# A change to a kernel

A Trainium2 kernel in raw Bass. Each change is traced through the code before it is run; then its result is given, and at the end why.

## The inputs

From the reference program:

~~~python
D_MODEL = 1024
BATCH = 1
SEQ = 512
DEPTH = 2
DEC_BATCH = 8
DEC_SEQ = 1
PAST_LEN = 256
PAGE_SIZE = 128
N_A = DEPTH // 2
N_B = DEPTH - N_A
HEAD_DIM = 64
N_HEADS = D_MODEL // (2 * HEAD_DIM)
QK_DIM = N_HEADS * 2 * HEAD_DIM
V_DIM = N_HEADS * 2 * HEAD_DIM
D_FF = ((8 * D_MODEL // 3 + 255) // 256) * 256
CONV_WIDTH = 31
ROPE_THETA = 10000.0
Q_BLOCK = 128
EPS = 1e-6
LAMBDA_STD = 0.1
kernel_name = "yoco_conformer_diffattn_step"
_drawn_inputs = setup_inputs
def setup_inputs(seed: int = 0) -> dict:
    key = jax.random.key(seed)
    ks = jax.random.split(key, 32)
    n_pages = PAST_LEN // PAGE_SIZE
    n_pool = (DEC_BATCH * n_pages * 5) // 4
    f32 = jnp.float32
    nrm = lambda k, shape, s: jax.random.normal(k, shape, f32) * s
    gain = lambda k, shape: 1.0 + 0.02 * jax.random.normal(k, shape, f32)
    page_table = jax.random.permutation(ks[5], n_pool)[:DEC_BATCH * n_pages]
    page_table = page_table.reshape(DEC_BATCH, n_pages).astype(jnp.int32)
    return {
        "x_prompt": nrm(ks[0], (BATCH, SEQ, D_MODEL), 1.0),
        "x_sample": nrm(ks[1], (DEC_BATCH, DEC_SEQ, D_MODEL), 1.0),
        "state_conv": nrm(ks[2], (N_A, DEC_BATCH, CONV_WIDTH - 1, D_MODEL), 0.5),
        "cache_k": nrm(ks[3], (n_pool, PAGE_SIZE, N_HEADS, 2 * HEAD_DIM), 1.0),
        "cache_v": nrm(ks[4], (n_pool, PAGE_SIZE, N_HEADS, 2 * HEAD_DIM), 1.0),
        "page_table": page_table,
        "norm_ffn": gain(ks[6], (DEPTH, 2, D_MODEL)),
        "ffn_w_in": nrm(ks[7], (DEPTH, 2, D_MODEL, 2 * D_FF), D_MODEL ** -0.5),
        "ffn_w_out": nrm(ks[8], (DEPTH, 2, D_FF, D_MODEL), D_FF ** -0.5),
        "norm_mix": gain(ks[9], (DEPTH, D_MODEL)),
        "conv_w_in": nrm(ks[10], (N_A, D_MODEL, 2 * D_MODEL), D_MODEL ** -0.5),
        "conv_b_in": nrm(ks[11], (N_A, 2 * D_MODEL), 0.02),
        "conv_dw": nrm(ks[12], (N_A, CONV_WIDTH, D_MODEL), CONV_WIDTH ** -0.5),
        "conv_dw_b": nrm(ks[13], (N_A, D_MODEL), 0.02),
        "conv_ln_g": gain(ks[14], (N_A, D_MODEL)),
        "conv_ln_b": nrm(ks[15], (N_A, D_MODEL), 0.02),
        "conv_w_out": nrm(ks[16], (N_A, D_MODEL, D_MODEL), D_MODEL ** -0.5),
        "conv_b_out": nrm(ks[17], (N_A, D_MODEL), 0.02),
        "kv_norm": gain(ks[18], (D_MODEL,)),
        "w_kv": nrm(ks[19], (D_MODEL, QK_DIM + V_DIM), D_MODEL ** -0.5),
        "w_q": nrm(ks[20], (N_B, D_MODEL, QK_DIM), D_MODEL ** -0.5),
        "lambda_q1": nrm(ks[21], (N_B, HEAD_DIM), LAMBDA_STD),
        "lambda_k1": nrm(ks[22], (N_B, HEAD_DIM), LAMBDA_STD),
        "lambda_q2": nrm(ks[23], (N_B, HEAD_DIM), LAMBDA_STD),
        "lambda_k2": nrm(ks[24], (N_B, HEAD_DIM), LAMBDA_STD),
        "subln_g": gain(ks[25], (N_B, 2 * HEAD_DIM)),
        "w_o": nrm(ks[26], (N_B, V_DIM, D_MODEL), V_DIM ** -0.5),
        "norm_final": gain(ks[27], (D_MODEL,)),
    }
def setup_inputs(seed=0):
    import zlib
    import numpy as np
    out = dict(_drawn_inputs(seed))
    spreads = {}
    factors = {'norm_ffn': 3.76,
     'norm_mix': 2.667,
     'conv_b_in': 2.754,
     'conv_ln_g': 3.259,
     'conv_ln_b': 2.867,
     'kv_norm': 2.906,
     'lambda_q1': 4.077,
     'lambda_k1': 6.874,
     'subln_g': 41.346,
     'norm_final': 9.702,
     'conv_b_out': 5.392}
    for name, (base, spread) in spreads.items():
        noise = np.random.default_rng([zlib.crc32(name.encode()), seed]).standard_normal(out[name].shape)
        drawn = base * np.exp(spread * noise) if base else spread * noise
        out[name] = __import__('jax').numpy.asarray(drawn.astype(out[name].dtype))
    for name, factor in factors.items():
        out[name] = (out[name] * factor).astype(out[name].dtype)
    return out
~~~

## The kernel

This version passes the check below. Parts that the changes do not touch are left out, as marked.

~~~python
import math
from contextlib import ExitStack
import numpy as np
import concourse.bass as bass
from concourse import mybir
from concourse.alu_op_type import AluOpType as ALU
F32 = mybir.dt.float32
F32R = mybir.dt.float32r
BF16 = mybir.dt.bfloat16
I32 = mybir.dt.int32
ACT = mybir.ActivationFunctionType
AX = mybir.AxisListType
P = 128
D = 1024
KD = D // P
SEQ = 512
NS = 8
T = SEQ + NS
HALF = T // 2
# ... lines 20 to 23 left out
CW = 31
# ... lines 25 to 30 left out
LAM_INIT = 0.8 - 0.6 * math.exp(-0.3 * 1)
# ... lines 32 to 35 left out
PAIRS = KD // 2
ITEMS = 7
GW = 2 * P
NEG = -1.0e30
# ... lines 40 to 47 left out
C_ID, C_ROT, C_MASK, C_PAIR, C_EVEN, C_ODD = 0, P, 2 * P, 3 * P, 3 * P + HD, 3 * P + HD + 1
NCST = C_ODD + 1
# ... lines 50 to 52 left out
STEPS_OF = (B11, B21, T3, N2, N1, T4, B22)
# ... lines 54 to 58 left out
    def __init__(self, kind, tiles, chunks, weights, f=0, part=0):
        self.kind, self.tiles, self.chunks, self.weights, self.f, self.part = kind, tiles, chunks, weights, f, part
        self.groups = PARTS[part] // 2 if kind == "up" else chunks // 4
        self.items = ITEMS * self.groups if kind == "up" else chunks
        self.final = kind in ("conv_out", "o") or kind == "down" and part == len(PARTS) - 1
        self.chunk0 = self.unit0 = self.pair0 = self.h0 = self.group0 = self.set = self.next = self.prev = None
# ... lines 65 to 80 left out
        made = []
        for part, n in enumerate(PARTS):
# ... lines 83 to 85 left out
    phases = (ffn(0) + [Phase("conv_in", KD, 2 * KD, pair(c_in[0])), Phase("conv_out", KD, KD, square(c_out[0]))]
              + ffn(1) + [Phase("k", KD, KD, square(w_kv[:, 0:D])), Phase("v", KD, KD, square(w_kv[:, D:2 * D]))]
              + ffn(2) + [Phase("q", KD, KD, square(w_q[0])), Phase("o", KD, KD, square(w_o[0]))] + ffn(3))
    item = unit = pairs = h = sets = group = 0
    for ph in phases:
        ph.chunk0, ph.unit0, ph.pair0, ph.h0, ph.group0 = item, unit, pairs, h, group
# ... lines 92 to 101 left out
        if ph.kind in ("conv_in", "k", "q") or ph.kind == "up" and ph.part == 0:
            ph.set = sets
            sets += 1
        elif ph.kind in ("v", "up"):
# ... lines 106 to 109 left out
def trunk(nc, xT, vec_d, cst_d, rope_d, lam_d, stateT, state, cache_k, cache_v, pages, w_in, w_out, c_in, c_out,
          w_kv, w_q, w_o, y_d, conv_d, new_state_d, k_d, v_d, vs_d):
    q_dram = nc.dram_tensor("q_dram", (NS, D), F32, kind="Internal").ap()
    phases = plan(w_in, w_out, c_in, c_out, w_kv, w_q, w_o)
    KIND = {}
    for ph in phases:
        KIND.setdefault(ph.kind, []).append(ph)
    last_phase = phases[-1]
    with ExitStack() as ctx:
        def sb(name, shape, dt=F32):
            return ctx.enter_context(nc.sbuf_tensor(name, shape, dt))
        def sem(name):
            return ctx.enter_context(nc.semaphore(name))
# ... lines 123 to 134 left out
        h_hi = place("h_hi", [P, KF, T], F32R)
        h_lo = place("h_lo", [P, KF, T], F32R)
# ... lines 137 to 140 left out
        rstd = place("rstd", [P, T])
        acc = place("acc", [P, T])
        sq = place("sq", [P, 2, T])
        t_gate = place("t_gate", [P, 2, T])
        t_act = place("t_act", [P, 2, T])
        t_out = place("t_out", [P, 2, T])
        vec = place("vec", [P, NVEC])
        cst = place("cst", [P, NCST])
        ones_d = place("ones_d", [P, P])
        ident_b = place("ident_b", [P, P], BF16)
        mask_b = place("mask_b", [P, P], BF16)
# ... lines 152 to 154 left out
        sub_g = place("sub_g", [P, 1])
        lam_s = place("lam_s", [1, 8])
# ... lines 157 to 172 left out
        XG, HH, HL = where["xg_hi"][0], where["h_hi"][0], where["h_lo"][0]
        room = MIX * T * 4
        def over(base, size, items):
            made, at = [], base
            for name, shape in items:
                made.append(place(name, shape, at=at))
                at = where[name][1]
            assert at <= base + size, (items, at - base - size)
            return made
        lam_row, lam_prod = over(XG + 60320, 2080, [("lam_row", [1, 4, HD]), ("lam_prod", [1, 2, HD])])
# ... lines 183 to 201 left out
        class Room:
            def __init__(self, name, combos_at, raw_at, up_at, hi_at, lo_at):
# ... lines 204 to 210 left out
                self.h_lo = put("hs_lo", [P, KD, T], lo_at, F32R)
        low = Room("low", 0, 79040, 103616, 62400, 108160)
# ... lines 213 to 218 stand in the diff
        K_SLOTS = [page[:, i, :] for i in range(4)]
        V_FIRST = [page[:, 4, :], page[:, 5, :], spare[:, 0, :], spare[:, 1, :], page_4[:, :]]
        V_ALL = K_SLOTS + V_FIRST
        BATCH = NS // 2
        ps_all = ctx.enter_context(nc.psum_tensor("ps_all", [P, 8, 512], F32))
# ... lines 224 to 230 stand in the diff
        s1_added, s2_added, s3_added, s4_added = ([sem(f"s{k}_added{i}") for i in range(2)] for k in range(1, 5))
        p1_copied, taken, gate_made, h_made = sem("p1_copied"), sem("taken"), sem("gate_made"), sem("h_made")
# ... lines 233 to 235 left out
        weights_ready = sem("weights_ready")
        chunk_used = sem("chunk_used")
        drained = sem("drained")
        act_done = sem("act_done")
        h_hi_made = sem("h_hi_made")
        h_ready = sem("h_ready")
        xg_hi_made = sem("xg_hi_made")
        xg_ready = sem("xg_ready")
# ... lines 244 to 249 left out
        rstd_made = sem("rstd_made")
        inputs = sem("inputs")
        in_rope = [sem("in_rope_k"), sem("in_rope_q")]
        const_done = sem("const_done")
        mask_made = sem("mask_made")
        lam_step = sem("lam_step")
# ... lines 256 to 260 left out
        v_copied = sem("v_copied")
        vs_copied = sem("vs_copied")
        k_out, kv_out = sem("k_out"), sem("kv_out")
        out_done = sem("out_done")
# ... lines 265 to 275 left out
        x_in = [sem(f"x_in{i}") for i in range(4)]
# ... lines 277 to 312 left out
        N_IN = 16 * 3
        N_K_OUT, N_KV_OUT = 16 * KD, 16 * (KD + 1)
        N_OUT = 16 * (KD + 2)
        block = ctx.enter_context(nc.Block())
# ... lines 317 to 323 left out
        W11, S1, W22, S3, W12 = range(5)
        BLOCK_OF = (W11, W12, S3, W11, S1, W22, W12)
        FREED_BY = {S3: 2, S1: 4, W22: 5, W11: 6, W12: 6}
        raw_loads = []
        filled = [0] * 10
        need = [0] * 10
        landed = {}
        for ph in phases:
# ... lines 332 to 349 stand in the diff
            return raw[:, s, 0:width] if s < 4 else rooms[ph.f].raw[:, s - 4, 0:width]
        def adds_of(ph, g):
            second = in_second(ph, g)
# ... lines 353 to 356 left out
        def sums_of(ph, g, i):
            return ITEMS * (ph.group0 + g) + TAKEN_BY[i]
# ... lines 359 to 364 stand in the diff
            return vec[:, at:at + 1]
# ... lines 366 to 370 left out
        SET_AFTER = {("down", 0): 1, ("conv_out", 0): 2, ("down", 1): 3, ("down", 2): 5, ("o", 0): 6, ("down", 3): None}
        READY_BEFORE = {}
        COPIED_BEFORE = {}
        ready = copied = 0
# ... lines 375 to 378 left out
        SUMS_BEFORE = {("down", 0): KD, ("conv_out", 0): 2 * KD, ("down", 1): 3 * KD, ("down", 2): 4 * KD,
# ... lines 380 to 386 stand in the diff
        Q0 = KIND["q"][0].unit0
# ... lines 388 to 415 left out
        def fresh(ph):
            return ph.kind in ("conv_in", "k", "q") or ph.kind == "up" and ph.part == 0 and ph.f != 2
        def store_pairs(engine, half, pairs):
            cols = slice(half * HALF, (half + 1) * HALF)
            for i in pairs:
                engine.wait_ge(final_done[half], 2 * i + 2)
                engine.dma_start(y_d[:, 2 * i:2 * i + 2, cols], x[:, 2 * i:2 * i + 2, cols]).then_inc(out_done, 16)
# ... lines 423 to 434 stand in the diff
                sp.dma_start(past[m % 4], stateT[:, m]).then_inc(in_past, 16)
# ... lines 436 to 447 left out
            def load_v_page(i):
# ... lines 449 to 451 left out
                if before is not None:
                    sp.wait_ge(v_page_used, before + 1)
                sp.dma_start(V_ALL[slot], page_of(i, cache_v)).then_inc(v_page_full[slot], 16)
            first = phases[0]
# ... lines 456 to 464 stand in the diff
            load(first, 3)
            load(first, 4)
            for m in range(4):
                load_past(m)
            for ph in phases:
# ... lines 470 to 488 left out
                else:
                    if ph.kind == "up" and ph.part == 0 and ph.f == 1:
                        sp.wait_ge(h_ready, ph.h0)
# ... lines 492 to 499 stand in the diff
                            load_past(m)
            store_pairs(sp, 0, range(KD // 2))
            store_pairs(sp, 1, (1, 3))
            sp.wait_ge(k_out, N_K_OUT)
            sp.wait_ge(kv_out, N_KV_OUT)
# ... lines 505 to 510 stand in the diff
                tiles = tiles or range(ph.tiles)
                pe.wait_ge(weights_ready, n + 1)
                if c < 2 and ph.prev.kind == "up":
                    last = ph.prev.groups - 1
                    pe.wait_ge(taken, sums_of(ph.prev, last, 4 if c else 5 if last % 2 == 0 else 3))
                elif u >= 2:
                    pe.wait_ge(drained, u - 1)
                opening = (c == 0 or c == 1 and ph.kind == "conv_out") and ph.kind != "v"
                for k in tiles:
                    if k in between:
# ... lines 521 to 527 stand in the diff
                        hi, lo, ready = h_hi[:, MIX + k], h_lo[:, MIX + k], (o_lo_made, HEADS + 1 if 1 in halves else k + 1)
                    else:
                        hi, lo, ready = xg_hi[:, k], xg_lo[:, k], (xg_ready, READY_BEFORE[ph.set] + k + 1)
                    if opening or ph.kind == "o" and c < 2:
                        pe.wait_ge(*ready)
                    for i, (w, m) in enumerate(((w_hi, hi), (w_hi, lo), (w_lo, hi))):
                        for s in halves:
                            mm = nc.tensor.matmul(unit[slot][:, s, :], w[:, ring, k * P:(k + 1) * P],
                                                  m[:, s * HALF:(s + 1) * HALF], start=k == 0 and i == 0,
                                                  stop=k == ph.tiles - 1 and i == 2)
                if halves[-1] == 1 and tiles[-1] == ph.tiles - 1:
                    mm.then_inc(chunk_used, 1)
                elif ph is last_phase and c == KD - 1:
                    mm.then_inc(half_used, 1)
            def product(ph, g, i, q, pairs=range(PAIRS)):
                n, room = ph.chunk0 + ITEMS * g + i, rooms[ph.f]
                bank, ring = bank_of(g, i) + q, n % RING
                if pairs[0] == 0 and q == 0:
# ... lines 546 to 549 left out
                    elif i < 4 and g:
# ... lines 551 to 556 stand in the diff
                    if g == 0 and ph.part == 0:
                        pe.wait_ge(xg_ready, READY_BEFORE[ph.set] + j + 1 + (SEGMENT_OF[i] if j == PAIRS - 1 else 0))
                    hi, lo = room.x_hi[:, j, STEPS_OF[i], :], room.x_lo[:, j, STEPS_OF[i], :]
# ... lines 560 to 596 left out
            def variance(sums, free, stat):
                if not free:
                    pe.wait_ge(const_done, 3)
                pe.wait_ge(summed, sums)
                if free:
                    pe.wait_ge(*free)
                for s in range(2):
                    mm = nc.tensor.matmul(stat[:, s, :], ones_d[:, :], acc[:, s * HALF:(s + 1) * HALF], start=True, stop=True)
                mm.then_inc(var_done, 1)
# ... lines 606 to 759 left out
            for ph in phases:
# ... lines 761 to 769 left out
                def up():
                    for g in range(ph.groups):
                        if g == 0 and ph.part == 0:
# ... lines 773 to 778 left out
# ... lines 779 to 804 stand in the diff
                        elif ph.kind == "o" and c < 2:
                            chunk(ph, c, halves=(1,))
# ... lines 807 to 832 left out
        def _(act):
            def round_hi(n):
                item = items[n]
                ph, width = item.ph, (item.ph.tiles if item.ph.kind != "up" else KD) * P
                if item.i is None:
                    s, full = landed[n]
                    src = raw_of(ph, s, width)
                    act.wait_ge(raw_full[s], full)
                else:
                    g, second = item.group - ph.group0, in_second(ph, item.group - ph.group0)
                    src = block_of(ph, g, BLOCK_OF[item.i])
                    if item.i in (0, 1, 5):
                        s, full = landed[item.group, BLOCK_OF[item.i]]
                        act.wait_ge(raw_full[s], full)
                    else:
                        act.wait_ge({2: s3_added, 3: s2_added, 4: s1_added, 6: s4_added}[item.i][second], adds_of(ph, g))
                if n >= RING:
                    act.wait_ge(chunk_used, n - RING + 1)
                nc.scalar.activation(w_hi[:, n % RING, 0:width], src, ACT.Copy).then_inc(hi_made, 1)
            def step(n):
                if n + 2 < len(items):
                    round_hi(n + 2)
# ... lines 855 to 869 stand in the diff
                    copy_x(s, m)
                    if m % 2:
                        combos_hi(s, j, 0, 7, 4, 2)
                elif m % 2 == 0:
                    copy_x(s, m)
                    combos_hi(s, j, *SEGMENTS[0], 0, 1)
                else:
                    copy_x(s, m)
                    combos_hi(s, j, *SEGMENTS[1], 0, 2)
                    combos_hi(s, j, *SEGMENTS[2], 2, 2)
                    combos_hi(s, j, *SEGMENTS[3], 3, 2)
                    combos_hi(s, j, *SEGMENTS[4], 4, 2)
# ... lines 882 to 892 left out
            def first_square(m):
                if m >= 3:
                    act.wait_ge(summed, m - 1)
                nc.scalar.activation(sq[:, m % 2, :] if m else acc[:, :], x[:, m, :], ACT.Square).then_inc(squared, 1)
# ... lines 897 to 921 stand in the diff
                        act.wait_ge(v_turned, KD)
# ... lines 923 to 949 stand in the diff
                    act.wait_ge(half_added, half + 1)
                    nc.scalar.activation(sq[:, 1, cols], x[:, KD - 1, cols], ACT.Square).then_inc(half_squared, 1)
# ... lines 952 to 955 left out
            def residual(ph):
# ... lines 957 to 964 left out
                for m in range(KD):
                    final = m == KD - 1
                    if final and ph is last_phase:
# ... lines 968 to 975 stand in the diff
                    else:
                        act.wait_ge(drained, ph.unit0 + m + 1)
                    if s in (2, 6):
                        if m == 0 and s == 2:
                            act.wait_ge(out_done, 16 * 2)
                        pair_hi(s, m)
# ... lines 982 to 989 stand in the diff
                    nc.scalar.activation(t_act[:, q, :], t_gate[:, q, :], ACT.Sigmoid, bias=col("b_in", KD + 2 * g + q)
                                         ).then_inc(act_done, 1)
# ... lines 992 to 1163 left out
        def _(dve):
# ... lines 1165 to 1170 left out
            def split_lo(n):
                item = items[n]
                ph, width = item.ph, (item.ph.tiles if item.ph.kind != "up" else KD) * P
                if item.i is None:
                    src = raw_of(ph, landed[n][0], width)
                else:
                    src = block_of(ph, item.group - ph.group0, BLOCK_OF[item.i])
                dve.wait_ge(hi_made, n + 1)
                nc.vector.tensor_tensor(w_lo[:, n % RING, 0:width], src, w_hi[:, n % RING, 0:width], ALU.subtract
                                        ).then_inc(weights_ready, 1)
            def step(n):
                if n + 2 < len(items):
                    split_lo(n + 2)
            def ahead(ph, g, c):
# ... lines 1185 to 1191 stand in the diff
                    i = nc.vector.tensor_tensor(st[:, T3, :], st[:, B22, :], st[:, B12, :], ALU.subtract)
                elif what == N2:
                    dve.wait_ge(x_summed, done + 1)
                    i = nc.vector.scalar_tensor_tensor(st[:, N2, :], st[:, N1, :], -1.0, st[:, B22, :], ALU.mult, ALU.subtract)
                else:
                    dve.wait_ge(x_summed, done + 3)
                    i = nc.vector.scalar_tensor_tensor(st[:, T4, :], st[:, N2, :], -1.0, st[:, B21, :], ALU.mult, ALU.subtract)
                i.then_inc(x_summed, 1)
# ... lines 1200 to 1206 stand in the diff
                if m % 2 == 0:
                    combine_x(s, j, N1)
# ... lines 1209 to 1220 stand in the diff
                        combos_lo(s, j, *SEGMENTS[i], PAIRS + i)
            def x_lo(s, m):
                dve.wait_ge(xg_hi_made, READY_BEFORE[s] + m + 1)
                nc.vector.scalar_tensor_tensor(at(xg_lo, m), at(x, m), gain(s, m), at(xg_hi, m), ALU.mult, ALU.subtract
                                               ).then_inc(xg_ready, 1)
            def rms(stat):
                made[0] += 1
                dve.wait_ge(rooted, made[0])
                link(nc.vector.scalar_tensor_tensor(halves(acc[:, :]), stat, EPS, halves(rstd[:, :]), ALU.add, ALU.mult))
                link(nc.vector.scalar_tensor_tensor(acc[:, :], acc[:, :], -0.5, rstd[:, :], ALU.mult, ALU.mult))
                nc.vector.scalar_tensor_tensor(rstd[:, :], acc[:, :], 1.5, rstd[:, :], ALU.add, ALU.mult).then_inc(rstd_made, 1)
                dve.wait_ge(rstd_made, made[0])
# ... lines 1233 to 1235 left out
            def first_sum(m):
                dve.wait_ge(squared, m + 1)
# ... lines 1238 to 1261 stand in the diff
                nc.vector.scalar_tensor_tensor(pairco[:, :], cst[:, C_ODD:C_ODD + 1], neglam[:, :], cst[:, C_EVEN:C_EVEN + 1],
# ... lines 1263 to 1271 left out
            def up(ph):
# ... lines 1273 to 1290 left out
                def up_first(g):
                    add(g, 6, room.up[:, :, first], room.up[:, :, first], 5, 5)
# ... lines 1293 to 1343 stand in the diff
                    dve.wait_ge(chunk_used, ph.chunk0 + ph.chunks)
# ... lines 1345 to 1356 left out
                    nc.vector.scalar_tensor_tensor(x[:, m, cols], x[:, m, cols], col("final", m), r, ALU.mult, ALU.mult
                                                   ).then_inc(final_done[half], 1)
            def residual(ph):
                key = (ph.kind, ph.f)
                s = SET_AFTER[key]
                for m in range(KD):
                    n = ph.chunk0 + m
                    if ph is last_phase and m == KD - 1:
# ... lines 1365 to 1372 stand in the diff
                        scaled(tm, m % 2).then_inc(drained, 1)
# ... lines 1374 to 1379 left out
                        nc.vector.tensor_tensor(halves(xm), unit[m % 2], halves(xm), ALU.add).then_inc(drained, 1)
# ... lines 1381 to 1388 stand in the diff
                    if m == KD - 1:
# ... lines 1390 to 1393 left out
                        sums = SUMS_BEFORE[key] + KD
# ... lines 1395 to 1401 stand in the diff
                        x_lo(s, m)
# ... lines 1403 to 1426 left out
                def gate(g, q):
                    dve.wait_ge(chunk_used, ph.chunk0 + 4 * g + 2 * q + 1)
                    scaled(t_gate[:, q, :], 0).then_inc(drained, 1)
                    ahead(ph, g, 2 * q)
# ... lines 1431 to 1512 left out
                    attention(ph, sine)
# ... lines 1514 to 1519 stand in the diff
# ... lines 1520 to 1825 left out
    cst = np.concatenate([np.eye(P, dtype=f32), rot, np.where(i[None, :] > i[:, None], NEG, 0.0).astype(f32),
                          (i[:, None] // 2 == np.arange(HD)[None, :]).astype(f32),
                          (i[:, None] % 2 == 0).astype(f32), (i[:, None] % 2 == 1).astype(f32)], axis=1)
# ... lines 1829 to 1862 left out
~~~

## The check

Each version is built for the chip and then run in the instruction-level simulator with its race detector on. The run must end, and the outputs must be finite and agree with the reference within bounds. A version can fail by a data race, a semaphore race, a deadlock, NaN or inf, wrong values, a read of memory that it has not written, or a refusal by the build. The simulator fills memory that was never written with NaN and refuses most reads of bytes that still belong to an earlier tile. The race detector takes semaphore waits and drains, with what follows from them, as order. Queue order serves between TensorE's matmuls and transposes, except in the row-tile case below; on another engine it does not order a compute instruction's write after an earlier compute instruction's read, whatever the distance. It also counts as data races, when nothing orders them, two engines on one PSUM bank and 32-partition quadrant, reads included; two matmuls from different row tiles of one tiling mode into one bank and quadrant; and two Pool instructions in which different Q7 cores both read or both write the same 16 partitions, the cores being counted from each operand's start partition. A wait on an engine's compute instruction covers its earlier compute instructions. Most reads of SBUF or PSUM bytes last written under another tensor's name are refused, padding included.

## Change 1, to the kernel above

~~~diff
--- before.py
+++ after.py
@@ -213,6 +213,10 @@
         high = Room("high", 66560, 0, 24576, 33280, 49920)
         rooms = (low, low, high, low)
         stage, = over(where["t_act"][0], 4 * T * 4, [("stage", [P, 8, HALF])])
+        stage_2, = over(XG + 108160, KD * T * 4, [("stage_2", [P, 8, HALF])])
+        w12_first, = over(XG + 62464, KD * P * 4, [("w12_first", [P, KD * P])])
+        def stage_of(s, j):
+            return stage_2 if s == 0 and j % 2 else stage
         own, dec_o, dec_sq, dec_n, z_dec = over(where["sq"][0], T * 4, [
             (n, [P, HD]) for n in ("own", "dec_o", "dec_sq", "dec_n")] + [("z_dec", [P, NS, HEADS, 2])])
         at_dec = [place("at_dec0", [P, NS * HD], at=where["acc"][0]), place("at_dec1", [P, NS * HD], at=where["sq"][0] + T * 4)]
@@ -224,7 +228,7 @@
         unit = [ps_all[:, 2 * s:2 * s + 2, 0:HALF] for s in range(2)]
         ps_stat = ps_all[:, 4:6, 0:HALF]
         ps_rot = ps_all[:, 6:8, 0:HALF]
-        ps_stat_up = ps_all[:, 6:8, 0:HALF]
+        ps_stat_up = ps_all[:, 0:2, 0:HALF]
         def halves(ap):
             return ap.rearrange("p (a b) -> p a b", a=2)
         raw_full = [sem(f"raw_full{s}") for s in range(10)]
@@ -332,18 +336,18 @@
             of_phase = []
             for g in range(ph.groups if ph.kind == "up" else 0):
                 first_in = ph.group0 + g == 0 or ph.kind == "up" and ph.f == 2 and ph.part == 0 and g == 0
-                for blk in (W11, S3, S1, W22, W12) if first_in else (S3, S1, W22, W11, W12):
+                for blk in (W11, W12, S3, S1, W22) if first_in else (S3, S1, W22, W11, W12):
                     s = blk + 5 * in_second(ph, g)
                     filled[s] += 16
                     landed[ph.group0 + g, blk] = (s, filled[s])
                     a, b = {W11: (0, 0), W12: (0, 1), W22: (1, 1), S1: (1, 0), S3: (1, 0)}[blk]
-                    of_phase.append((s, need[s], ph.weights(g, a, b)))
+                    of_phase.append((s, need[s], ph.weights(g, a, b), g, blk))
                     need[s] = ph.chunk0 + ITEMS * g + FREED_BY[blk] + 1
             for c in range(ph.chunks):
                 s = c % 4
                 filled[s] += 16
                 landed[ph.chunk0 + c] = (s, filled[s])
-                of_phase.append((s, need[s], ph.weights(c)))
+                of_phase.append((s, need[s], ph.weights(c), None, None))
                 need[s] = ph.chunk0 + c + 1
             raw_loads.append(of_phase)
         def raw_of(ph, s, width=KD * P):
@@ -359,6 +363,8 @@
         def ffn_of(s):
             return {0: 0, 2: 1, 4: 2, 6: 3}[s]
         def block_of(ph, g, block):
+            if ph.f == 2 and ph.part == 0 and g == 0 and block == W12:
+                return w12_first[:, :]
             return raw_of(ph, block + 5 * in_second(ph, g))
         def col(name, i):
             at = VEC[name] + i
@@ -380,7 +386,7 @@
                        ("o", 0): 5 * KD, ("down", 3): 6 * KD}
         SQUARES_BEFORE = {key: n + KD * (key != ("down", 0)) for key, n in SUMS_BEFORE.items()}
         MID_DVE = 10
-        EARLY = 5
+        EARLY = 7
         FFN_GROUPS = sum(PARTS) // 2
         LN_DIRECT = 4
         ln_sq = [tile[:, i, :] for tile in (sq, t_out, t_gate, t_act) for i in range(2)]
@@ -423,12 +429,13 @@
         @block.sync
         def _(sp):
             def load(ph, n):
-                s, after, block = raw_loads[phases.index(ph)][n]
+                s, after, source, g, block = raw_loads[phases.index(ph)][n]
                 if after:
                     sp.wait_ge(weights_ready, after)
-                width = GW if ph.kind == "up" else P
-                sp.dma_start(raw_of(ph, s, ph.tiles * P if ph.kind != "up" else KD * P).rearrange("p (k c) -> p k c", c=width),
-                             block).then_inc(raw_full[s], 16)
+                if ph.kind == "up":
+                    sp.dma_start(block_of(ph, g, block).rearrange("p (k c) -> p k c", c=GW), source).then_inc(raw_full[s], 16)
+                else:
+                    sp.dma_start(raw_of(ph, s, ph.tiles * P).rearrange("p (k c) -> p k c", c=P), source).then_inc(raw_full[s], 16)
             def load_past(m):
                 if m >= 4:
                     sp.wait_ge(state_added, m - 3)
@@ -456,9 +463,8 @@
             sp.dma_start(vec[:, :], vec_d).then_inc(vec_in, 16)
             for i in range(PAIRS):
                 sp.dma_start(x[:, 2 * i:2 * i + 2, :], xT[:, 2 * i:2 * i + 2, :]).then_inc(x_in[i], 16)
-                if i < 2:
+                if i < 3:
                     load(first, i)
-            load(first, 2)
             sp.dma_start(cst[:, :], cst_d).then_inc(inputs, 16)
             sp.dma_start(lam_row[0:1, :, :], lam_d).then_inc(inputs, 16)
             sp.dma_start(pages_s[0:1, :], pages).then_inc(inputs, 16)
@@ -492,8 +498,6 @@
                     if ph.kind == "up" and ph.part == 0 and ph.f == 3:
                         sp.wait_ge(chunk_used, ph.prev.chunk0 + 1)
                     for c in range(5 if ph is first else 0, n):
-                        if ph.kind == "up" and ph.part == 0 and ph.f == 2 and c == 4:
-                            sp.wait_ge(chunk_used, ph.chunk0)
                         load(ph, c)
                     if ph.kind == "up" and ph.part == 1 and ph.f == 0:
                         for m in range(4, KD):
@@ -505,6 +509,7 @@
             sp.wait_ge(out_done, N_OUT)
         @block.tensor
         def _(pe):
+            pe.wait_ge(const_done, 3)
             def chunk(ph, c, between=(), tiles=None, halves=(0, 1)):
                 n, u, slot = ph.chunk0 + c, ph.unit0 + c, c % 2
                 ring = n % RING
@@ -521,7 +526,7 @@
                         between[k]()
                     if ph.kind == "down":
                         room = rooms[ph.f]
-                        hi, lo, ready = room.h_hi[:, k], room.h_lo[:, k], (h_ready, ph.h0 - ph.tiles + k + 1)
+                        hi, lo, ready = room.h_hi[:, k], room.h_lo[:, k], (h_ready, ph.h0 - ph.tiles + k // 2 * 2 + 2)
                     elif ph.kind == "conv_out":
                         hi, lo, ready = h_hi[:, MIX + k], h_lo[:, MIX + k], (h_ready, ph.h0 - KD + k + 1)
                     elif ph.kind == "o":
@@ -551,6 +556,8 @@
                         pe.wait_ge(taken, sums_of(ph, g - 1, (5, 4, 6, 5)[i]) if i else sums_of(ph, g - 1, 3))
                     elif i == 5:
                         pe.wait_ge(p1_copied, ph.group0 + g + 1)
+                        if g == 0 and fresh(ph):
+                            pe.wait_ge(rstd_made, made + 1)
                     elif i in (4, 6):
                         pe.wait_ge(taken, sums_of(ph, g, 1 if i == 4 else 2))
                 for j in pairs:
@@ -779,26 +786,31 @@
                             for i in range(2):
                                 for q in range(2):
                                     product(ph, g, i, q, late)
-                            if fresh(ph):
-                                variance(sums, (rstd_made, made) if made else None, ps_stat_up)
                         else:
                             for i in range(2):
                                 for q in range(2):
                                     product(ph, g, i, q)
                         for i in range(2, ITEMS):
-                            if i == 3 and g == 0 and ph.part == 0:
-                                pe.wait_ge(rstd_made, made + fresh(ph))
-                                if ph.f == 2:
-                                    pe.wait_ge(v_copied, KD)
+                            if i == 3 and g == 0 and fresh(ph):
+                                variance(sums, (p1_copied, ph.group0 + 1), ps_stat_up)
+                            elif i == 3 and g == 0 and ph.part == 0:
+                                pe.wait_ge(v_copied, KD)
                             for q in range(2):
                                 product(ph, g, i, q)
+                def down_ramp():
+                    early, late = range(ph.tiles - 2), range(ph.tiles - 2, ph.tiles)
+                    for tiles in (early, late):
+                        for c in range(2):
+                            chunk(ph, c, tiles=tiles)
                 def plain():
                     for c in range(ph.chunks):
                         if ph is last_phase and c == KD - 1:
                             for half in range(2):
                                 chunk(ph, c, {3: lambda: last_variance(sums + KD, 0)} if half else (), halves=(half,))
-                        elif ph.kind == "conv_out" and c < 2:
-                            if c == 0:
+                        elif ph.kind in ("conv_out", "down") and c < 2:
+                            if c == 0 and ph.kind == "down":
+                                down_ramp()
+                            elif c == 0:
                                 ramp()
                         elif c == 0 and fresh(ph):
                             chunk(ph, c, {EARLY: lambda: variance(sums, (rstd_made, made), ps_stat)})
@@ -855,15 +867,17 @@
             def ahead(ph, g, c):
                 step(ph.chunk0 + 4 * g + c)
             def copy_x(s, m):
-                if m % 2 == 0 and m:
-                    act.wait_ge(xg_ready, READY_BEFORE[s] + m // 2)
+                stage, apart = stage_of(s, m // 2), 2 if s == 0 else 1
+                if m % 2 == 0 and m >= 2 * apart:
+                    act.wait_ge(xg_ready, READY_BEFORE[s] + m // 2 - apart + 1)
                 to = stage[:, B11:B11 + 2, :] if m % 2 == 0 else stage[:, B21:B21 + 2, :]
                 nc.scalar.activation(to, halves(x[:, m, :]), ACT.Copy, scale=gain(s, m)).then_inc(x_copied, 1)
             def combos_hi(s, j, first, end, sums, copies):
                 act.wait_ge(x_copied, COPIED_BEFORE[s] + 2 * j + copies)
                 if sums:
                     act.wait_ge(x_summed, 2 * COPIED_BEFORE[s] + 4 * j + sums)
-                nc.scalar.activation(rooms[ffn_of(s)].x_hi[:, j, first:end, :], stage[:, first:end, :], ACT.Copy).then_inc(xg_hi_made, 1)
+                nc.scalar.activation(rooms[ffn_of(s)].x_hi[:, j, first:end, :], stage_of(s, j)[:, first:end, :], ACT.Copy
+                                     ).then_inc(xg_hi_made, 1)
             def pair_hi(s, m):
                 j = m // 2
                 if j < PAIRS - 1:
@@ -897,25 +911,37 @@
             act.wait_ge(const_done, 3)
             load_log_exp()
             act.wait_ge(vec_in, 16)
-            for m in range(KD):
-                if m % 2 == 0:
-                    act.wait_ge(x_in[m // 2], 16)
-                pair_hi(0, m)
-                if m == 1:
-                    round_hi(0)
+            act.wait_ge(x_in[0], 16)
+            copy_x(0, 0)
+            copy_x(0, 1)
+            act.wait_ge(x_in[1], 16)
+            copy_x(0, 2)
+            copy_x(0, 3)
+            combos_hi(0, 0, 0, 7, 4, 2)
+            round_hi(0)
+            combos_hi(0, 1, 0, 7, 4, 2)
+            act.wait_ge(x_in[2], 16)
+            pair_hi(0, 4)
+            pair_hi(0, 5)
             round_hi(1)
-            for m in range(KD):
-                first_square(m)
-            act.wait_ge(inputs, N_IN)
-            nc.scalar.activation(ident_b[:, :], cst[:, C_ID:C_ID + P], ACT.Copy).then_inc(mask_made, 1)
-            nc.scalar.activation(mask_b[:, :], cst[:, C_MASK:C_MASK + P], ACT.Copy).then_inc(mask_made, 1)
-            act.wait_ge(lam_step, 2)
-            nc.scalar.activation(lam_s[0:1, 2:4], lam_s[0:1, 0:2], ACT.Exp).then_inc(lam_step, 1)
-            act.dma_start(new_state_d, state[:, 1:CW - 1, :]).then_inc(out_done, 16)
+            act.wait_ge(x_in[3], 16)
+            pair_hi(0, 6)
+            pair_hi(0, 7)
+            def first_work(i):
+                if i < 2:
+                    for m in range(4 * i, 4 * i + 4):
+                        first_square(m)
+                elif i == 2:
+                    act.wait_ge(inputs, N_IN)
+                    nc.scalar.activation(ident_b[:, :], cst[:, C_ID:C_ID + P], ACT.Copy).then_inc(mask_made, 1)
+                    nc.scalar.activation(mask_b[:, :], cst[:, C_MASK:C_MASK + P], ACT.Copy).then_inc(mask_made, 1)
+                    act.wait_ge(lam_step, 2)
+                    nc.scalar.activation(lam_s[0:1, 2:4], lam_s[0:1, 0:2], ACT.Exp).then_inc(lam_step, 1)
+                    act.dma_start(new_state_d, state[:, 1:CW - 1, :]).then_inc(out_done, 16)
             def up(ph):
                 def copy_p1(g):
                     act.wait_ge(chunk_used, ph.chunk0 + ITEMS * g + 1)
-                    act.wait_ge(gate_made, ph.group0 + g)
+                    act.wait_ge(gate_made, 2 * (ph.group0 + g))
                     if g == 0 and ph.part:
                         act.wait_ge(x_made, KD * (len(PARTS) * ph.f + ph.part))
                     elif g == 0 and ph.f == 2:
@@ -923,27 +949,35 @@
                         act.wait_ge(vs_copied, KD)
                     b = bank_of(g, 0)
                     nc.scalar.activation(t_gate[:, :, HALF:T], ps_all[:, b:b + 2, 0:HALF], ACT.Copy).then_inc(p1_copied, 1)
-                def silu(g):
-                    act.wait_ge(gate_made, ph.group0 + g + 1)
-                    nc.scalar.activation(t_act[:, :, :], t_act[:, :, :], ACT.Silu).then_inc(act_done, 2)
-                def hidden_hi(g):
-                    act.wait_ge(h_made, ph.group0 + g + 1)
+                def silu(g, cols=slice(0, T), made=2):
+                    act.wait_ge(gate_made, 2 * (ph.group0 + g) + (1 if cols.start == 0 and made == 1 else 2))
+                    nc.scalar.activation(t_act[:, :, cols], t_act[:, :, cols], ACT.Silu).then_inc(act_done, made)
+                def hidden_hi(g, cols=slice(0, T), made=2):
+                    act.wait_ge(h_made, 2 * (ph.group0 + g) + (1 if cols.start == 0 and made == 1 else 2))
                     if ph.f == 2 and ph.part == 0 and g == 0:
                         act.wait_ge(kv_out, N_KV_OUT)
-                    nc.scalar.activation(rooms[ph.f].h_hi[:, 2 * g:2 * g + 2, :], t_out[:, :, :], ACT.Copy).then_inc(h_hi_made, 2)
+                    nc.scalar.activation(rooms[ph.f].h_hi[:, 2 * g:2 * g + 2, cols], t_out[:, :, cols], ACT.Copy
+                                         ).then_inc(h_hi_made, made)
+                first, second, last = slice(0, HALF), slice(HALF, T), ph.groups - 1
                 for g in range(ph.groups):
                     for i in range(ITEMS):
                         step(ph.chunk0 + ITEMS * g + i)
+                        if ph is phases[0] and g == 0:
+                            first_work(i)
                         if g and i == 1:
                             silu(g - 1)
                         elif g and i == 2:
                             hidden_hi(g - 1)
-                        elif not g and i == 1 and fresh(ph):
+                        elif not g and i == 3 and fresh(ph):
                             root(ps_stat_up)
+                        elif g == last and i == 4:
+                            silu(g, first, 1)
+                        elif g == last and i == 6:
+                            hidden_hi(g, first, 1)
                         if i == 1:
                             copy_p1(g)
-                silu(ph.groups - 1)
-                hidden_hi(ph.groups - 1)
+                silu(last, second, 1)
+                hidden_hi(last, second, 1)
             def last_root():
                 for half in range(2):
                     cols = slice(half * HALF, (half + 1) * HALF)
@@ -968,8 +1002,7 @@
                         act.wait_ge(summed, sums + m - 1)
                         last_root()
                         continue
-                    if not final:
-                        step(ph.chunk0 + m)
+                    step(ph.chunk0 + m)
                     act.wait_ge(summed, sums + m - 1)
                     if ph.kind == "down":
                         act.wait_ge(x_made, KD * (len(PARTS) * ph.f + ph.part) + m + 1)
@@ -982,8 +1015,6 @@
                     elif s is not None:
                         nc.scalar.activation(at(xg_hi, m), at(x, m), ACT.Copy, scale=gain(s, m)).then_inc(xg_hi_made, 1)
                     nc.scalar.activation(sq[:, m % 2, :], at(x, m), ACT.Square).then_inc(squared, 1)
-                    if final:
-                        step(ph.chunk0 + m)
             def conv_in(ph):
                 def sigmoid(g, q):
                     act.wait_ge(drained, ph.unit0 + 4 * g + 2 * q + 1)
@@ -1185,7 +1216,7 @@
                 step(ph.chunk0 + 4 * g + c)
             def combine_x(s, j, what):
                 dve.wait_ge(x_copied, COPIED_BEFORE[s] + 2 * j + (1 if what == N1 else 2))
-                st, done = stage, 2 * COPIED_BEFORE[s] + 4 * j
+                st, done = stage_of(s, j), 2 * COPIED_BEFORE[s] + 4 * j
                 if what == N1:
                     i = nc.vector.tensor_tensor(st[:, N1, :], st[:, B11, :], st[:, B12, :], ALU.subtract)
                 elif what == T3:
@@ -1200,7 +1231,7 @@
             def combos_lo(s, j, first, end, count):
                 dve.wait_ge(xg_hi_made, READY_BEFORE[s] + count)
                 room = rooms[ffn_of(s)]
-                nc.vector.tensor_tensor(room.x_lo[:, j, first:end, :], stage[:, first:end, :], room.x_hi[:, j, first:end, :],
+                nc.vector.tensor_tensor(room.x_lo[:, j, first:end, :], stage_of(s, j)[:, first:end, :], room.x_hi[:, j, first:end, :],
                                         ALU.subtract).then_inc(xg_ready, 1)
             def pair_sums(s, m):
                 j = m // 2
@@ -1209,12 +1240,14 @@
                 else:
                     for what in (T3, N2, T4):
                         combine_x(s, j, what)
+            def pair_before_lo(s, m):
+                if m and m % 2 == 0:
+                    combos_lo(s, m // 2 - 1, 0, 7, m // 2)
             def pair_lo(s, m):
                 j = m // 2
                 if j < PAIRS - 1:
-                    if m % 2:
-                        combos_lo(s, j, 0, 7, j + 1)
-                elif m % 2 == 0:
+                    return
+                if m % 2 == 0:
                     combos_lo(s, j, *SEGMENTS[0], PAIRS)
                 else:
                     for i in range(1, len(SEGMENTS)):
@@ -1238,24 +1271,34 @@
                 if m >= 2:
                     dve.wait_ge(summed, m)
                 nc.vector.tensor_tensor(acc[:, :], acc[:, :], sq[:, m % 2, :], ALU.add).then_inc(summed, 2 if m == 1 else 1)
-            for m in range(KD):
+            for m in range(4):
+                pair_sums(0, m)
+            combos_lo(0, 0, 0, 7, 1)
+            split_lo(0)
+            combos_lo(0, 1, 0, 7, 2)
+            pair_sums(0, 4)
+            pair_sums(0, 5)
+            combos_lo(0, 2, 0, 7, 3)
+            split_lo(1)
+            for m in (6, 7):
                 pair_sums(0, m)
                 pair_lo(0, m)
-                if m == 1:
-                    split_lo(0)
-            split_lo(1)
-            for m in range(1, KD):
-                first_sum(m)
-            dve.wait_ge(inputs, N_IN)
-            nc.vector.tensor_tensor(lam_prod[0:1, :, :], lam_row[0:1, 0:4:2, :], lam_row[0:1, 1:4:2, :], ALU.mult
-                                    ).then_inc(lam_step, 1)
-            dve.wait_ge(lam_step, 1)
-            nc.vector.tensor_reduce(lam_s[0:1, 0:2], lam_prod[0:1, :, :], AX.X, ALU.add).then_inc(lam_step, 1)
+            def first_work(i):
+                if i < 2:
+                    for m in range(4 * i, 4 * i + 4):
+                        if m:
+                            first_sum(m)
+                elif i == 2:
+                    dve.wait_ge(inputs, N_IN)
+                    nc.vector.tensor_tensor(lam_prod[0:1, :, :], lam_row[0:1, 0:4:2, :], lam_row[0:1, 1:4:2, :], ALU.mult
+                                            ).then_inc(lam_step, 1)
+                    dve.wait_ge(lam_step, 1)
+                    nc.vector.tensor_reduce(lam_s[0:1, 0:2], lam_prod[0:1, :, :], AX.X, ALU.add).then_inc(lam_step, 1)
+                    nc.vector.tensor_scalar(sub_g[:, :], col("sub", 0), 1.0 - LAM_INIT, None, ALU.mult)
             def lambda_sum():
                 dve.wait_ge(lam_step, 3)
                 nc.vector.tensor_scalar(lam_s[0:1, 4:5], lam_s[0:1, 3:4], lam_s[0:1, 2:3], LAM_INIT, ALU.subtract, ALU.subtract
                                         ).then_inc(lam_step, 1)
-            nc.vector.tensor_scalar(sub_g[:, :], col("sub", 0), 1.0 - LAM_INIT, None, ALU.mult)
             def spread_lambda():
                 dve.wait_ge(lam_step, 5)
                 link(nc.vector.tensor_scalar(neglam[:, :], ps_all[:, 7, 300:301], float(D), None, ALU.mult))
@@ -1293,51 +1336,67 @@
                 def gate_second(g):
                     dve.wait_ge(taken, sums_of(ph, g, 4))
                     add(g, 7, t_gate[:, :, second], t_gate[:, :, second], 6, 6)
-                def gate(g):
-                    dve.wait_ge(taken, sums_of(ph, g, 6))
-                    nc.vector.tensor_tensor(t_act[:, :, :], t_gate[:, :, :], rstd[:, :].unsqueeze(1).broadcast_to([P, 2, T]), ALU.mult
-                                            ).then_inc(gate_made, 1)
-                def hidden(g):
-                    dve.wait_ge(act_done, ph.pair0 + 2 * g + 2)
+                def gate(g, cols=slice(0, T), made=2):
+                    dve.wait_ge(taken, sums_of(ph, g, 1 if cols.start == 0 and made == 1 else 6))
+                    nc.vector.tensor_tensor(t_act[:, :, cols], t_gate[:, :, cols],
+                                            rstd[:, cols].unsqueeze(1).broadcast_to([P, 2, cols.stop - cols.start]), ALU.mult
+                                            ).then_inc(gate_made, made)
+                def hidden(g, cols=slice(0, T), made=2):
+                    dve.wait_ge(act_done, ph.pair0 + 2 * g + (1 if cols.start == 0 and made == 1 else 2))
                     dve.wait_ge(h_hi_made, ph.h0 + 2 * g)
-                    nc.vector.scalar_tensor_tensor(t_out[:, :, :], room.up[:, :, :], -1.0, t_act[:, :, :], ALU.mult, ALU.mult
-                                                   ).then_inc(h_made, 1)
-                def hidden_lo(g):
-                    dve.wait_ge(h_hi_made, ph.h0 + 2 * g + 2)
-                    nc.vector.tensor_tensor(room.h_lo[:, 2 * g:2 * g + 2, :], t_out[:, :, :], room.h_hi[:, 2 * g:2 * g + 2, :],
-                                            ALU.subtract).then_inc(h_ready, 2)
+                    dve.wait_ge(taken, sums_of(ph, g, 5))
+                    nc.vector.scalar_tensor_tensor(t_out[:, :, cols], room.up[:, :, cols], -1.0, t_act[:, :, cols], ALU.mult, ALU.mult
+                                                   ).then_inc(h_made, made)
+                def hidden_lo(g, cols=slice(0, T), made=2):
+                    dve.wait_ge(h_hi_made, ph.h0 + 2 * g + (1 if cols.start == 0 and made == 1 else 2))
+                    nc.vector.tensor_tensor(room.h_lo[:, 2 * g:2 * g + 2, cols], t_out[:, :, cols],
+                                            room.h_hi[:, 2 * g:2 * g + 2, cols], ALU.subtract).then_inc(h_ready, made)
+                last = ph.groups - 1
                 for g in range(ph.groups):
-                    n = ph.chunk0 + ITEMS * g
+                    n, opening = ph.chunk0 + ITEMS * g, ph is phases[0] and g == 0
                     step(n)
+                    if opening:
+                        first_work(0)
                     if g:
                         gate_second(g - 1)
                         gate(g - 1)
                     step(n + 1)
+                    if opening:
+                        first_work(1)
                     if g:
                         hidden(g - 1)
-                    elif fresh(ph):
-                        rms(ps_stat_up)
                     step(n + 2)
-                    if g:
-                        hidden_lo(g - 1)
-                    step(n + 3)
-                    if ph is phases[0] and g == 0:
-                        lambda_sum()
+                    if opening:
+                        first_work(2)
                     if ph.f == 2 and ph.part == 0 and g == 0:
                         dve.wait_ge(v_turned, KD)
                         dve.wait_ge(vs_copied, KD)
                     gate_first(g)
+                    if g:
+                        hidden_lo(g - 1)
+                    step(n + 3)
+                    if opening:
+                        lambda_sum()
+                    if g == last:
+                        gate(g, first, 1)
                     step(n + 4)
+                    if g == 0 and fresh(ph):
+                        rms(ps_stat_up)
                     thirds(g)
                     step(n + 5)
                     up_second(g)
+                    if g == last:
+                        up_first(g)
+                        hidden(g, first, 1)
                     step(n + 6)
-                    up_first(g)
-                g = ph.groups - 1
-                gate_second(g)
-                gate(g)
-                hidden(g)
-                hidden_lo(g)
+                    if g == last:
+                        hidden_lo(g, first, 1)
+                    else:
+                        up_first(g)
+                gate_second(last)
+                gate(last, second, 1)
+                hidden(last, second, 1)
+                hidden_lo(last, second, 1)
             def last_half(ph, half):
                 cols = slice(half * HALF, (half + 1) * HALF)
                 if half:
@@ -1365,8 +1424,9 @@
                         last_half(ph, 0)
                         last_half(ph, 1)
                         continue
-                    if m < KD - 1:
-                        step(n)
+                    step(n)
+                    if s in (2, 6):
+                        pair_before_lo(s, m)
                     dve.wait_ge(chunk_used, n + 1)
                     xm, tm = at(x, m), t_gate[:, m % 2, :]
                     if ph.kind == "down":
@@ -1381,8 +1441,6 @@
                     if ph.f == 0 and ph.kind == "down" and ph.part < 2 and m < 4:
                         past_taps(4 * ph.part + m)
                     if not ph.final:
-                        if m == KD - 1:
-                            step(n)
                         continue
                     if s in (2, 6):
                         pair_sums(s, m)
@@ -1395,7 +1453,6 @@
                         dve.wait_ge(squared, SQUARES_BEFORE[key] + KD)
                         dve.wait_ge(summed, sums - 1)
                         nc.vector.tensor_tensor(acc[:, :], acc[:, :], sq[:, m % 2, :], ALU.add).then_inc(summed, 1)
-                        step(n)
                     elif s in (2, 6):
                         pair_lo(s, m)
                     elif s is not None:
@@ -1514,6 +1571,7 @@
             def v(ph):
                 for m in range(KD):
                     step(ph.chunk0 + m)
+                    pair_before_lo(4, m)
                     pair_sums(4, m)
                     pair_lo(4, m)
                     dve.wait_ge(chunk_used, ph.chunk0 + m + 1)
~~~

### Trace

1. Hunks in order.
 - 213: `stage_2` at XG+108160 (`[P, 8, HALF]` f32, 8·260·4 = 8320 B); `w12_first` at XG+62464, 4096 B; `stage_of` picks `stage_2` for s=0, odd j.
 - 224: `ps_stat_up` moves from banks 6–7 to banks 0–1.
 - 332/359: W12 is loaded second in a first group; f=2's first W12 goes to `w12_first`.
 - 380: EARLY 5→7.
 - 423–492: `load` uses `block_of`; three loads interleave with x; the c==4 wait is removed.
 - 505–779: PE waits const_done at the start; `down` readiness is by pairs; product 5 waits `rstd_made`; variance moves to i==3; `down_ramp` is new.
 - 855–982: ACT stage choice, explicit prologue, `first_work`, halves for the last group, `step` moved in `residual`.
 - 1185–1514: DVE counterparts; `pair_before_lo` delays combos_lo.

2. Sizes. KD·T·4 = 8·520·4 = 16640 B for `stage_2`'s cap and 8320 B needed; `w12_first` is 1024·4 = 4096 B, equal to its cap KD·P·4. Both asserts hold.

3. Does `stage_2` overlap live bytes? Room low has lo_at=108160 for `hs_lo` (f32r `[P,8,520]`, 16640 B), so `stage_2` lies on `h_lo` of low, first written by `hidden_lo` of f=0. Low's raw is at 79040 and up at 103616: raw is 6·4096 = 24576 B, ending 103616; up is 2·520·4 = 4160, ending 107776. So `stage_2` misses raw and up. The last reads of `stage_2` are combos_lo(0,3) on DVE itself, whose completion count `xg_ready` is waited on by PE before products at j=3, and `hidden_lo` follows through taken, act_done and h_hi_made. Order exists. Reads of `h_lo` come after its own writes. This closes.

4. Does `w12_first` at 62464..66560 overlap? Room high: combos_at 66560, raw 0..24576, up 24576..28736, hi 33280..49920, lo 49920..66560 (16640 B). So `w12_first` is the tail of high's `h_lo`: byte 12544 in, tile 12544/2080 = 6.03, tiles 6 and 7. PARTS sizes are left out, but h_lo tile 6 is written by group 3 of f=2, after group 0's W12 is rounded and split (weights_ready, taken waits). Reads as `w12_first` use item 1 and item 6, plus the `add` for S4 on an unseen engine; all precede group 3. In low's terms, hi_at 62400..79040 is `hs_hi` of low: `w12_first` sits in its tile 0, used by f=1's last `down`. The load at f=2 overwrites `hs_hi` of f=1's down? Between them lie k and v phases, and xg_hi (XG+0 to 16640 or so) and xg_lo are in that region too. T·KD·4 = 16640 each, so xg_hi and xg_lo occupy at most about 33280 if adjacent; the XG layout lines are left out.

5. When does SP issue that load? The c==4 wait `chunk_used >= ph.chunk0` was removed; W12 is now index 1 of the list. The wait left is `need[s]` on slot W12+5·second and whatever stands in lines 470–488, which are left out and may hold a wait for high's raw (XG+0 onward). Slots s<4 are in the common `raw`; W12 = 4 is in rooms[f].raw[0], i.e. XG+0, which held xg_hi used by k and v: that is what the removed wait protected. Redirecting to XG+62464 replaces it. Readers of XG+62464 as low `hs_hi` tile 0 are the last f=1 down chunks. Slot 0..3 blocks of f=2 wait `need` through weights of the v chunks, at `weights_ready >= v.chunk0 + c + 1` for index 0 (W11 = slot 0). Slot 0's last use is v chunk 4: need = v.chunk0+5. W11 is index 0 and SP is in order, so W12 is issued after weights_ready ≥ v.chunk0+5, where split_lo of v chunk 4 waited hi_made, whose round_hi waited chunk_used ≥ v.chunk0+4−RING+1. RING is left out; f=1's down lies at least 8 k chunks earlier. So the bytes are free of f=1's down for any RING below 12. Was the old index 4 list order similar? It is consistent.

6. Does attention or k/v scratch use XG+62464 then? Lines 183–201 place scratch there, unseen; the room of `lam_row` and `lam_prod`, XG+60320..62400, ends just below. `page`, `spare` and the like are not visible. That stays undecided here.

7. `gate_made`, `h_made` now count 2 per group. copy_p1 waits 2·(group0+g); silu 2·()+1 or 2; the last group increments 1+1, the others 2. Totals match. act_done: silu increments 2 or 1+1, awaited as pair0+2g+1/2. h_hi_made likewise. conv_in also increments act_done but is included in the unseen pair0.

8. Product ordering on `ps_stat_up`. Group 0, i=0 uses bank_of(0,0); if banks 0–1 hold P1, variance at i==3 waits p1_copied, then overwrites banks 0–1. bank_of is left out; the wait `(p1_copied, group0+1)` for item 0's bank matches, and item 5's wait for p1_copied shows that item 5 reuses item 0's banks, now with a `rstd_made` wait added. `if i == 5 … if g == 0 and fresh(ph): pe.wait_ge(rstd_made, made + 1)`: `product` is nested outside the up loop; its `made` must exist in that scope. Lines 606–759 are between; `made` used in up() is set in the phase loop of the same `_(pe)` function, as `sums` is. Both are locals of `_(pe)`, so closure resolves; the old call `pe.wait_ge(rstd_made, made + fresh(ph))` used the same name.

9. Deadlock trial in group 0. PE: products 0,1,2, variance (needs p1_copied, summed), 3, 4, then 5 waits rstd_made. ACT: i=0 step, first_work(0) squares, i=1 step, first_work(1), copy_p1, i=2 first_work(2), i=3 step, root. DVE: step(0), first_work(0), step(1), first_work(1), step(2), first_work(2), gate_first, step(3), lambda_sum, step(4), rms, thirds. Is copy_p1 blocked? gate_made ≥ 0. ACT step(n) rounds n+2: S3, item 2, needs s3_added (Pool, or such). ACT's first_work(2) waits lam_step 2 from DVE's first_work(2), before gate_first. DVE step(2) does split_lo(4), needing hi_made 5, from ACT i=2 step, ahead of ACT's first_work(2). DVE gate_first waits p1_copied, and chunk_used for item 1. DVE step(4) splits 6, needing hi_made 7, from ACT i=4 step, which follows root at i=3. Root needs var_done: PE needs p1_copied (ACT i=1) and summed (DVE first_work(1)). Both come earlier. ACT round_hi(6) waits s4_added and chunk_used 6−RING+1; with RING = 3, item 3, PE products 0..3, needing weights up to 3 and `taken` at i=4 onward. No cycle.

10. first_square(m) waits summed ≥ m−1 at m≥3. ACT squares 0–3 in work 0: m=3 needs summed 2, DVE m=1 gives 2. Work 1: m=4 needs 3. ACT copy_p1 comes after work 1 and DVE work 1 needs split_lo(3) done, hi_made 4 from ACT i=1 step, before work 1. Fine. Squares use acc and sq; x loads were awaited by ACT, and DVE only reads sq.

11. Prologue counts, s=0. DVE combine_x N1 (j=1) waits x_copied 3, supplied by copy_x(0,2). combos_hi(0,0) waits x_summed 4, then (0,1) 8. combos_lo(0,0) waits xg_hi 1. copy_x(0,4), j=2: waits xg_ready 1, the reuse of `stage` after combos_lo(0,0). For m=6: xg_ready 2, after combos_lo(0,1) frees `stage_2`. DVE pair_sums(0,4) follows ACT. DVE split_lo(0) needs hi_made 1, by round_hi(0), after combos_hi(0,0). No cycle; x_hi of `stage` is read by the same ACT engine earlier, and copy_x's wait on combos_lo, which itself waits that combos_hi, covers the WAR.

12. For s=2,6,4: combos_lo(j) is now done by pair_before_lo at m=2j+2; ACT's copy_x at even m waits xg_ready j. In DVE residual m, pair_before_lo precedes the x update that ACT needs; ACT's combos_hi for j happened at odd m, following x_summed from DVE's pair_sums at odd m. Is there a cycle with ACT's out_done or step? DVE step(n) at m needs hi_made n+3 from ACT step(n), issued at ACT m start, after ACT m−1 work including combos_hi(j), which needs x_summed of DVE m−1. Fine. At m=6, j=2 is flushed before j=3. For v, m=2,4,6 likewise. COPIED wait for j=3: pair_lo unchanged.

13. The moved `step` at m=KD−1 in ACT `residual`: ACT rounds n+2, possibly item 1 of the next up phase. Waits: raw_full and chunk_used n+2−RING+1. With RING=3, chunk n must be used, and PE runs that chunk on drained and weights; DVE step(n) before its chunk_used wait needs hi_made n+3. PE chunk n needs only split n. With RING=2 it would need chunk n+1's completion; but for other m the same step already ran first, so RING permits it. But item 1 of next up needs W12: for f=1 `first_in` false, so W12 comes as index 4, slot 9, in room low's raw, and SP may wait. Old late step was after the final square; raw for slots ≥4 lies at low 79040, which for f=1 follows conv_out; SP waits `h_ready >= ph.h0` for f=1, earlier. For f=3 SP waits chunk_used prev.chunk0+1, satisfied early in o. No cycle is visible.

14. down_ramp: early tiles for c=0,1, then late ones. Chunks c=0 and 1 use slots 0,1; opening holds only for c==0 in "down" (`c == 1 and ph.kind == "conv_out"`). In late tiles c=0 goes before c=1, so its h_ready waits cover c=1; early likewise. ready count: k//2·2+2, k = tiles−1 → tiles; even tiles needed, groups of 2. The half increments of h_ready: tile pair last gives +1 for the first columns, +1 for the second; waiting for the full 2 is right. start at k==0, chunk_used only when tiles[-1]==tiles−1, order c=0,1 holds. Wait c<2: `taken` for the previous group's banks (sums 5, 4 or 3), repeated in the late pass, satisfied. Banks 0–3 open with disjoint banks per chunk halves. In the late pass the accumulation continues.

15. PE ramp versus last group: DVE's `gate(g, first,1)` waits taken sums+1, after gate_first by DVE itself? gate_first writes t_gate[:, :, first]; taken is incremented by adds; TAKEN count 1 presumably is gate_first's. copy_p1 writes t_gate second half only, and later adds `thirds` touch t_gate second. t_act first half is written while ACT silu for g−1 ended (hidden(g−1) waited act_done). t_out first: hidden waits h_hi_made h0+2g, and hidden_lo(g−1) preceded on DVE; the WAR on the same DVE engine, hidden_lo(g−1) reads t_out then hidden writes it, has between them waits on `taken` of later DVE adds, which covers earlier instructions. The half case: hidden(last, first) waits taken 5, after hidden_lo(g−1). gate(last, first) writing t_act: hidden(g−1) read t_act on DVE; taken sums+1 from gate_first, issued after hidden(g−1), covers it. In the middle, gate(g−1) writes t_act after hidden(g−2): wait taken 6 of a later instruction covers.

16. up_first in the last group precedes hidden's wait taken 5. Order of adds: gate_first 1, thirds 2–3?, up_second 5?, up_first, gate_second 6. `add(g, 6,…,5,5)` for up_first reads as: item index 6, taken 5 awaited or produced? gate_second: `dve.wait_ge(taken, sums_of(ph, g, 4))`, `add(g, 7, …, 6, 6)`, and gate waits `sums_of(…,6)`. So the last arguments look like item indices: sums_of(ph,g,i) uses `TAKEN_BY[i]`, i an item. gate_first's index is then 1, and `up_first` 5, `gate_second` 6. PE's chunk waits use 5 or 4 or 3 likewise. hidden(first) waits index 5, up_first. hidden(second) comes after both. TAKEN_BY order is fixed by the unchanged sequence: gate_first, thirds, up_second, up_first, gate_second in both versions. gate_first relative to hidden_lo(g−1) moved, no taken changes.

17. gate(first) needs rstd: for the last group, rms ran in group 0 at step 4, provided groups > 1; PARTS//2 ≥ 2 since sum(PARTS) = 22 in a few parts. When part 0 had one group gate(first) would read stale rstd; the `{("down",0)}, part<2, 4*part+m` hint shows about three parts, so about 3–4 groups each.

18. DVE sequence deadlock for the last group: DVE after step(n+3) waits taken (own). ACT i=4: step, then silu(first) waits gate_made +1, DVE after step(n+3), needing hi_made n+6 from ACT step i=3. Fine. DVE step(n+4) needs ACT i=4 step, before silu. DVE hidden(first), after step(n+5) (hi_made n+8 from ACT i=5), waits act_done. ACT i=6 step rounds n+8, then hidden_hi waits h_made from DVE before step(n+6). Fine. The moved gate_first before step(n+3): gate_first needs products 0..1 or 2, whose weights were split by step(n); no cycle. In group 0, f=2, its waits v_turned and vs_copied now precede step(n+3); PE i==3 waits v_copied first, after products 0–2. v_turned comes from PE in the late v work. Items up to 4 are split by step(n+2). v_copied presumably comes from an engine after v_turned, which PE does in lines 773–778 or the v phase; PE does not depend on split 5 there.

19. The old PE code for i==3, g==0, part 0, not fresh awaited `rstd_made, made`; for f=2 that is `made + 0`, with ps_stat_up no longer in banks 6–7; k's variance uses ps_stat. `elif` leaves v_copied for f=2 only, since other part-0 phases are fresh. For fresh phases the banks 6–7 had carried ps_stat_up; i=3 had to wait for that; now free. Does `acc` clash? rms writes acc and rstd at step 4, and `variance` reads acc. x update and summed of the next occur later.

20. EARLY 7: variance at k=7 of the first chunk for conv_in, k, q into banks 4–5; the free condition is unchanged, and drained work needing rstd follows. Fresh chunk 0 in k loop has k up to 7, so `if k in between` still runs. PE's initial const_done wait 3: ACT also waits it before x work, Pool/other makers do not need PE. `variance(… , (p1_copied, …))` skips const_done, supplied by PE's top wait.

21. PE banks 0–1 in group 0: variance writes after p1_copied on ACT; root (ACT) reads, rms (DVE) reads ps_stat_up at step 4. Are ACT and DVE reading banks 0–1 together? rms waits `rooted`, after ACT's read. Does another reader touch banks 0–1 then? gate_first reads items 0? P1 was copied to t_gate for adding, so DVE reads items 1.. banks. If gate_first reads item 0's bank on DVE (in PSUM), it must do so before variance overwrites; two PSUM inputs are illegal, hence the copy, and for item 0's product PE item 5 waits only p1_copied, so nothing else reads it. That line closes it.

22. lam: `lambda_sum` waits lam_step 3 at step 3; ACT gives it at i=2. sub_g moved in first_work(2) after `inputs`; `vec` use: DVE's gain reads earlier waited vec_in in left-out lines or through chain. sub_g is read in attention, far later. `out_done` on ACT: new_state DMA later in program, count unchanged; `state` readiness wait was not at this site either, and `state` comes at lines left out; later issue is only safer.

23. lam_row, in the room XG+60320..62400, is loaded at start and read by DVE in first_work(2), now during group 0. Does f=0's x_hi/x_lo (combos at 0 in low) overlap it? x_hi/x_lo each 4·7·260·4 = 29120 B, two = 58240 < 60320. hs_hi at 62400 starts after lam_prod. In the old code the reads came earlier, yet no writer touches 60320–62400 in this span. Closed.

24. Weighing: waits moved consistently, counts match, and no visible cycle or overlap. The riskiest new access is the `w12_first` load with the removed `chunk_used` wait, ordered behind `need` of W11 by SP's queue; scratch placements there are unprinted. The second is banks 0–1 for statistics, closed by p1_copied and the new `rstd_made` wait. The forecast is a pass.

Verdict before the run: it passes the check (chance of passing: 66 in 100).

### Result

The version failed with a data race.

~~~text
RaceCondition: Single-core race (core 0)
WRITE(raw_more_high_124) without proper synchronization with prior op READ(xg_lo_50) which is PE instruction #7752, but this WRITE is only synchronized with PE instructions through #7691. The current op is SDMA packets on HWDGE queue of SP (qSPDynamicHW) engines 0,1,2,3,4,5,6,7,8,9,10,11,12,13,14,15 (#219 on engine 0).
Prior Instruction I-9916 :  PE Matmult out=[dt.float32@ps_all_set:[[4096, 128], [1, 260]]] in=[dt.float32r@xg_lo_50_set+520:[[4160, 128], [1, 260]], dt.float32r@w_hi_55_set+128:[[3072, 128], [1, 128]]] start_tensor_calc=False stop_tensor_calc=False tile_size=(128, 128) tile_position=(0, 0) 
Current Instruction I-559 :  SP DMACopy wait:S[weights_ready]>=214 out=[dt.float32@raw_more_high_124_set+4096:[[6144, 128], [256, 4], [1, 256]]] in=[dt.float32@w_in_set+11537408:[[5632, 128], [1441792, 4], [1, 256]]] queue=qSPDynamicHW mode=Copy oob_is_err=True cce_op=AluOpType.bypass single_packet=False ant_dge_precooked=True  update:S[raw_full8]+=16
~~~

## Trying a fix

The message: the SP load into `raw_more_high`+4096 (elements, hence slot 8, `raw_full8`, bytes 16384 to 20480) races a PE read of tile 1 of `xg_lo`, which likely starts at XG+16640. The source offset is f=2's block (1, 0) of group 1, so this is S3 of group 1, index 5. Its own wait, `weights_ready` 214, belongs to f=1. The preceding loads reach `weights_ready` = `ph.chunk0`; with ring 3 (row 3072) that proves `chunk_used` only to `ph.chunk0 - 3`, so V chunks may still read `xg_lo`. The deleted wait at `c == 4` guarded W12 and every later load in the high room; moving W12 to `w12_first` excused W12 alone. A repair must hold index 5 onward behind the last V chunk; indices 0 to 4 avoid that room and may stay early.

~~~diff
--- before.py
+++ after.py
@@ -499,4 +499,6 @@
                         sp.wait_ge(chunk_used, ph.prev.chunk0 + 1)
                     for c in range(5 if ph is first else 0, n):
+                        if ph.kind == "up" and ph.part == 0 and ph.f == 2 and c == 5:
+                            sp.wait_ge(chunk_used, ph.chunk0)
                         load(ph, c)
                     if ph.kind == "up" and ph.part == 1 and ph.f == 0:
~~~

`chunk_used` at `ph.chunk0` covers every V matmul, and the SP queue carries the wait to slots 5 to 9 and the later slot 4. No cycle should arise: V's matmuls need of the next phase no more than the look-ahead rounding of items 0 and 1, whose W11 and W12 are indices 0 and 1, before the wait. The residual risk lies behind the first fault: unprinted Pool addressing of `w12_first`, scratch near XG+62464, and the reordered last-group halves. A pass is somewhat likelier than not. Chance of passing: 72 in 100.

The patched version passed the check.

The run confirms that the race is gone and that no second fault shows; the patched version was not run on a chip. The patch cures the fault. It gives up starting group 1's loads during V's last chunks; W12's early load stays. Another place would be `load` itself, for slots above 4. "Indices 0 to 4 avoid that room" is too wide: `w12_first` lies in high's `h_lo`; they avoid high's `raw`. That 214 belongs to f=1 rests on left-out lines.

## Why change 1 failed

The rule that decides is the checker's: semaphore order is required between the PE read and the SP write. Before the change, the single wait at `c == 4`, passed once in the SP queue, protected every later load as well as its own. A chip is exposed too: the Trainium skill's architecture page says engines synchronize only through semaphores. Corruption there was not run.

The trace in hindsight. Step 5 went wrong: "Redirecting to XG+62464 replaces it." It assumed that the removed wait guarded W12 alone, and never asked what index 5 writes. The printed `for g in range(ph.groups ...)`, `s = blk + 5 * in_second(ph, g)`, the `rooms[ph.f].raw[:, s - 4, ...]` line and `high = Room("high", 66560, 0, ...)` show slots 5 to 9 landing from XG+4096. Step 5 also saw that W11's wait lags the reads by RING, but applied this only to f=1's `down`.

Step 24's "waits moved consistently" was therefore false. Step 4 is wrong in a detail: `w12_first` covers bytes 64 to 4160 of low's `hs_hi`, so tiles 0 and 1, not tile 0 alone. Step 13 reasons over RING = 2 and 3; the message shows 3. It also reads its wait one chunk too late: `chunk_used` is a count, so with RING = 3 the wait asks only for chunks up to n−1, and with RING = 2 for chunks up to n. No cycle follows from either, and the patched version ran to its end.

To carry over. When a one-time wait inside a queue's loop is removed because one load was redirected, list every later load on that queue and check which of them still overwrites the buffer the wait guarded with no other wait that orders it after the readers.
